# A change to a kernel

A Trainium2 kernel in Tile. Each change is traced through the code before it is run; then its result is given, and at the end why.

## The inputs

From the reference program:

~~~python
D_MODEL = 1024
BATCH = 1
SEQ = 256
DEPTH = 1
GLA_HEADS = 4
GLA_DK = 64
GLA_DV = 128
GLA_GATE_RANK = 16
GLA_GATE_TEMP = 16.0
GLA_CHUNK = 64
SWA_HEADS = 8
SWA_KV_HEADS = 2
SWA_HEAD_DIM = 64
SWA_WINDOW = 128
SWA_BLOCK = 128
PEER_HEADS = 8
PEER_N_KEYS = 128
PEER_N_EXPERTS = PEER_N_KEYS * PEER_N_KEYS
PEER_QUERY_DIM = 256
PEER_TOPK = 16
PEER_TOKEN_BLOCK = 128
RMS_EPS = 1e-6
GLA_QK_WIDTH = GLA_HEADS * GLA_DK
GLA_WIDTH = GLA_HEADS * GLA_DV
SWA_WIDTH = SWA_HEADS * SWA_HEAD_DIM
SWA_KV_WIDTH = SWA_KV_HEADS * SWA_HEAD_DIM
MIX_WIDTH = GLA_WIDTH + SWA_WIDTH
IN_WIDTH = 2 * GLA_QK_WIDTH + GLA_WIDTH + GLA_GATE_RANK + GLA_WIDTH + SWA_WIDTH + 2 * SWA_KV_WIDTH
DEPTH_2 = 2
N_HEADS = 8
HEAD_DIM = D_MODEL // N_HEADS
Q_LORA = 256
KV_LORA = 128
IDX_HEADS = 8
IDX_DIM = 64
IDX_TOPK_MAX = 256
N_KV_GROUPS = 2
HEADS_PER_GROUP = N_HEADS // N_KV_GROUPS
CMP_LEN = 32
CMP_STRIDE = 16
CMP_HID = 256
SLC_BLK = 64
N_SLC_MAX = 16
WIN = 512
D_FF = 4 * D_MODEL
Q_BLK = 128
def setup_inputs(seed=0):
    out = dict(first_inputs(seed))
    for name, value in second_inputs(seed + 1).items():
        if name != "x":
            out[name + "_2"] = value
    return out
def setup_inputs(seed=0):
    import zlib
    import numpy as np
    out = dict(_drawn_inputs(seed))
    spreads = {}
    factors = {'norm2_g': 3.291,
     'b_gla_alpha': 2.944,
     'gla_norm_g': 3.818,
     'swa_norm_g': 3.269,
     'g_attn_2': 2.708,
     'g_mlp_2': 15.709,
     'a_g_q_lat_2': 3.11,
     'a_g_kv_lat_2': 8.0,
     'a_g_k_idx_2': 3.164,
     'g_kv_shared_2': 200.0,
     'cmp_pos_k_2': 28.37,
     'g_final_2': 175.449,
     'cmp_pos_v_2': 64.0}
    for name, (base, spread) in spreads.items():
        noise = np.random.default_rng([zlib.crc32(name.encode()), seed]).standard_normal(out[name].shape)
        drawn = base * np.exp(spread * noise) if base else spread * noise
        out[name] = __import__('jax').numpy.asarray(drawn.astype(out[name].dtype))
    for name, factor in factors.items():
        out[name] = (out[name] * factor).astype(out[name].dtype)
    return out
~~~

## The kernel

This version passes the check below. Parts that the changes do not touch are left out, as marked.

~~~python
import itertools
from contextlib import ExitStack
import numpy as np
import concourse.bass as bass
import concourse.tile as tile
from concourse import mybir
F32 = mybir.dt.float32
F32R = mybir.dt.float32r
F16 = mybir.dt.float16
U32 = mybir.dt.uint32
AF = mybir.ActivationFunctionType
ALU = mybir.AluOpType
# ... lines 13 to 15 left out
P = 128
T = 256
D = 1024
KC = D // P
EPS = 1e-6
# ... lines 21 to 24 left out
def weight_order():
# ... lines 26 to 28 left out
    o += [("peer_u", (e,), 1024) for e in range(P)] + [("peer_v", (e,), 1024) for e in range(P)]
# ... lines 30 to 35 left out
class Kernel:
    def __init__(self, ctx, tc, ins):
        self.tc, self.nc, self.ins = tc, tc.nc, ins
        self.ctx = ctx
        self.cpool = ctx.enter_context(tc.tile_pool(name="consts", bufs=1))
        self.ring = ctx.enter_context(tc.tile_pool(name="ring", bufs=1))
        self.small = ctx.enter_context(tc.tile_pool(name="small", bufs=4))
        self.psum = ctx.enter_context(tc.tile_pool(name="psum", bufs=8, space=PSUM))
# ... lines 44 to 47 left out
        self.order, self.used, self.raw, self.made = weight_order(), 0, [], []
        self.ahead, self.calm, self.big = 2, 1, None
        self.first_big = [p[:2] for p in self.order].index(("a_w_o", (1,)))
    def ps(self):
        return self.psum.tile([P, 512], F32, name="ps", tag="ps", bufs=8)
    def fetch(self, count):
        while len(self.raw) < min(self.used + count, len(self.order)):
            n = len(self.raw)
            name, idx, cols = self.order[n]
            src = self.ins[name]
            for i in idx:
                src = src[i]
            big = self.big is not None and n >= self.first_big and (n - self.first_big) % 2 == 0
# ... lines 61 to 63 left out
            self.raw.append((pool, raw[:, :cols]))
    def prefetch(self, count):
        self.fetch(count)
        while len(self.made) < min(self.used + count, len(self.order)):
            (pool, raw), self.raw[len(self.made)] = self.raw[len(self.made)], None
            hi, lo = (pool.tile([P, 1024], F32R, name=f"w_{s}", tag=f"w_{s}", bufs=3) for s in ("hi", "lo"))
            cols = raw.shape[-1]
            self.split(raw, hi[:, :cols], lo[:, :cols])
            self.made.append((hi, lo))
    def weight(self, name, *idx, last=False):
        n = self.used
        assert self.order[n][:2] == (name, idx), (self.order[n], name, idx)
        self.prefetch(1 if last else 1 + self.ahead)
        if last:
            self.fetch(1 + self.ahead)
        self.used += 1
        w, self.made[n] = self.made[n], None
        return w
# ... lines 82 to 84 left out
        return t
    def bcast_row(self, pool, src, n, name, **kw):
        return self.load(pool, bass.AP(tensor=src.tensor, offset=src.offset, ap=[[0, P], [1, n]]), [P, n], name, **kw)
    def sumsq(self, src, out, scale=1.0):
        n = src.shape[-1]
        junk = self.small.tile([P, 512], F32, name="sq_junk", tag="sq_junk", bufs=1)
        self.nc.scalar.activation(junk[:, :n], src, AF.Square, scale=scale, accum_out=out)
    def power(self, v, n):
        r = self.small.tile([P, 8], F32, name="rstd_r")
        self.nc.gpsimd.tensor_tensor(out=r[:, :n], in0=v, in1=self.mhalf[:, :n], op=ALU.pow)
        return r[:, :n]
    def rstd(self, ssq, n, cols):
        v = self.small.tile([P, 4], F32, name="rstd_v")
        self.nc.vector.tensor_scalar(v[:, :cols], ssq, 1.0 / n, EPS, op0=ALU.mult, op1=ALU.add)
        return self.power(v[:, :cols], cols)
    def x_meansq(self, x=None, eps=EPS, tts=(0, 1)):
        nc = self.nc
        x = self.x if x is None else x
        n = len(tts)
        s = self.small.tile([P, 2, 2], F32, name="x_ssq")[:, :n]
        for i, tt in enumerate(tts):
            for h in range(2):
                self.sumsq(x[:, tt, h * 512:(h + 1) * 512], s[:, i, h:h + 1])
        v = self.small.tile([P, 2], F32, name="x_ms")[:, :n]
        nc.vector.tensor_tensor(out=v, in0=s[:, :, 0], in1=s[:, :, 1], op=ALU.add)
        nc.vector.tensor_scalar(v, v, 1.0 / D, eps, op0=ALU.mult, op1=ALU.add)
        return v
    def pair(self, pool, name, n=KC):
        return tuple(pool.tile([P, n, T], F32R, name=f"{name}_{s}") for s in ("hi", "lo"))
    def transposes(self, src, evac, chunks=range(0, KC, 2)):
        for k in chunks:
            p = self.ps().rearrange("p (k t) -> p k t", k=2)
            for kk in range(2):
                for tt in range(2):
                    self.nc.tensor.transpose(p[:, kk, tt * P:(tt + 1) * P],
                                             src[:, tt, (k + kk) * P:(k + kk + 1) * P], self.ident)
            evac(k, p)
    def x_T(self, gains, src=None):
        nc = self.nc
        def evac(k, p):
            for g, (hi, lo) in gains:
                for kk in range(2):
                    c = g[:, k + kk:k + kk + 1]
                    nc.scalar.activation(hi[:, k + kk], p[:, kk], AF.Copy, scale=c)
# ... lines 129 to 144 stand in the diff
            nc.scalar.activation(full[:, 0], p[:, 0], AF.Identity, scale=g[:, 0:1], bias=s[:, 0:1])
            nc.vector.tensor_scalar(full[:, 1], p[:, 1], g[:, 1:2], s[:, 1:2], op0=ALU.mult, op1=ALU.add)
            self.split(full, hi[:, k:k + 2], lo[:, k:k + 2])
    def split_T(self, src, out, chunks):
        hi, lo = out
        self.transposes(src, lambda k, p: self.split(p, hi[:, k:k + 2], lo[:, k:k + 2]), chunks)
    def split(self, src, hi, lo):
        self.nc.scalar.copy(hi, src)
        return self.nc.vector.tensor_tensor(out=lo, in0=src, in1=hi.bitcast(F32), op=ALU.subtract)
    def mm3(self, out, lhsT, rhs, start, stop):
        nc = self.nc
        nc.tensor.matmul(out, lhsT[0], rhs[0], start=start, stop=False)
        nc.tensor.matmul(out, lhsT[0], rhs[1], start=False, stop=False)
        nc.tensor.matmul(out, lhsT[1], rhs[0], start=False, stop=stop)
    def stationary_steps(self, name, tiles, hT, evac):
        tiles = list(tiles)
        for j0 in range(0, len(tiles), 2):
            js = tiles[j0:j0 + 2]
            p = self.ps().rearrange("p (j t) -> p j t", j=2)
            for i, j in enumerate(js):
                hi, lo = self.weight(name, *(j if isinstance(j, tuple) else (j,)))
                for k in range(KC):
                    s = slice(k * P, (k + 1) * P)
                    self.mm3(p[:, i], (hi[:, s], lo[:, s]), (hT[0][:, k], hT[1][:, k]), k == 0, k == KC - 1)
                if i < len(js) - 1:
                    yield
            evac(js, p[:, :len(js)])
            yield
    def stationary(self, name, tiles, hT, evac, fill=lambda: None):
        for _ in self.stationary_steps(name, tiles, hT, evac):
            fill()
    def moving_steps(self, name, chunks, hT, evac, calm=None):
        p = [[self.ps() for _ in range(2)] for _ in range(2)]
# ... lines 178 to 206 stand in the diff
            self.nc.vector.tensor_add(self.x[:, tt, s], self.x[:, tt, s], p)
        else:
            self.nc.vector.scalar_tensor_tensor(self.x[:, tt, s], p, scale[:, tt:tt + 1], self.x[:, tt, s],
                                                op0=ALU.mult, op1=ALU.add)
    def col_to_row(self, col, n):
        p = self.ps()
        for k in range(n // P):
            self.nc.tensor.transpose(p[:, k * P:(k + 1) * P], col[:, k:k + 1].to_broadcast([P, P]), self.ident)
        return p[:, :n]
    def gated_add(self, pool, out, x, p, gate):
        t = pool.tile([P, 512], F32, name="gated", tag="gated", bufs=2)
        self.nc.vector.tensor_mul(t, p, gate)
        self.nc.vector.tensor_add(out, x, t)
    def ada_dot(self, pool, j, bufs):
        nc = self.nc
        w = pool.tile([P, D], F32, name="w_ada", tag="w_ada", bufs=bufs)
        nc.sync.dma_start(w, self.ins["w_ada"][j])
        junk = pool.tile([P, D], F32, name="ada_junk", tag="ada_junk", bufs=1)
        nc.vector.scalar_tensor_tensor(junk, w, 1.0, self.cact, op0=ALU.mult, op1=ALU.mult,
                                       accum_out=self.mod[:, j:j + 1])
    def late_modulation(self, w, c):
        nc = self.nc
        src = self.ins["c"]
        nc.sync.dma_start(c, bass.AP(tensor=src.tensor, offset=src.offset, ap=[[0, P], [1, D]]))
        nc.scalar.activation(c, c, AF.Silu)
        yield
        for k in range(KC):
            j, t = 5 * KC + k, w[k // 4][:, k % 4]
            nc.sync.dma_start(t, self.ins["w_ada"][j])
            yield
            nc.vector.scalar_tensor_tensor(t, t, 1.0, c, op0=ALU.mult, op1=ALU.mult, accum_out=self.mod[:, j:j + 1])
        m = self.mod_col(5)
        nc.vector.tensor_add(m, m, self.b_ada[:, 5 * KC:])
    def modulation(self, pool, which, bufs=3):
        nc = self.nc
        for s in which:
            for k in range(KC):
                self.ada_dot(pool, s * KC + k, bufs)
            m = self.mod[:, s * KC:(s + 1) * KC]
            nc.vector.tensor_add(m, m, self.b_ada[:, s * KC:(s + 1) * KC])
    def first_products(self, tmp, g12, hT):
        nc, ins = self.nc, self.ins
        b_ada = self.b_ada
        nc.sync.dma_start(self.ident, ins["c_ident"])
        for tt in range(2):
# ... lines 252 to 254 left out
        b1 = tmp.tile([P, KC], F32, name="b_scale")
        nc.vector.tensor_scalar(b1, b_ada[:, KC:2 * KC], 1.0, None, op0=ALU.add)
        r = self.power(self.x_meansq(), 2)
        diag = tmp.tile([P, 2, P], F32, name="diag_r")
        for tt in range(2):
            nc.vector.tensor_scalar(diag[:, tt], self.ident, r[:, tt:tt + 1], None, op0=ALU.mult)
        out = [self.ps().rearrange("p (j t) -> p j t", j=2) for _ in range(4)]
        px = [self.ps().rearrange("p (k t) -> p k t", k=2) for _ in range(KC // 2)]
        def columns(k):
            self.ada_dot(tmp, KC + k, 8)
            self.ada_dot(tmp, k, 8)
            gs, shift = self.mod[:, KC + k:KC + k + 1], self.mod[:, k:k + 1]
            nc.vector.scalar_tensor_tensor(gs, gs, b1[:, k:k + 1], g12[:, 0, k:k + 1], op0=ALU.add, op1=ALU.mult)
            nc.vector.tensor_add(shift, shift, b_ada[:, k:k + 1])
# ... lines 269 to 271 left out
        def products(k):
            full = tmp.tile([P, T], F32, name="h_full", tag="h_full", bufs=2)
            nc.scalar.activation(full, px[k // 2][:, k % 2], AF.Identity, scale=self.mod[:, KC + k:KC + k + 1],
                                 bias=self.mod[:, k:k + 1])
            self.split(full, hT[0][:, k], hT[1][:, k])
            hi, lo = self.weight("w_in_a", k)
            for j in range(8):
                s = slice(j * P, (j + 1) * P)
                self.mm3(out[j // 2][:, j % 2], (hi[:, s], lo[:, s]), (hT[0][:, k], hT[1][:, k]),
                         k == 0 and j % 2 == 0, k == KC - 1 and j % 2 == 1)
        columns(0)
        for k in range(KC):
            if k < KC - 1:
                columns(k + 1)
            products(k)
        return out
    def mod_col(self, s):
        return self.mod[:, s * KC:(s + 1) * KC]
    def scale_gain(self, s, gain):
        m = self.mod_col(s)
        self.nc.vector.scalar_tensor_tensor(m, m, 1.0, gain, op0=ALU.add, op1=ALU.mult)
        return m
    def gate_row(self, pool, s, name, scale=1.0, tag=None):
        row = pool.tile([P, 4, D], F32, name=name, tag=tag)[:, 0] if tag else pool.tile([P, D], F32, name=name)
        for h in range(2):
            p = self.col_to_row(self.mod_col(s)[:, 4 * h:4 * h + 4], 512)
            self.nc.scalar.activation(row[:, h * 512:(h + 1) * 512], p, AF.Copy, scale=scale)
        return row
    def mixer(self, hpool, dpool, x_dram):
        nc, ins, tc = self.nc, self.ins, self.tc
        with tc.tile_pool(name="mix", bufs=1) as pool:
            self.x = pool.tile([P, 2, D], F32, name="x_res")
            c = ins["c"]
            self.cact = pool.tile([P, D], F32, name="c_act")
            nc.sync.dma_start(self.cact, bass.AP(tensor=c.tensor, offset=c.offset, ap=[[0, P], [1, D]]))
            nc.scalar.activation(self.cact, self.cact, AF.Silu)
            self.mod = self.cpool.tile([P, 48], F32, name="mod")
            self.b_ada = self.cpool.tile([P, 48], F32, name="b_ada")
            hT = self.pair(hpool, "hT")
            g12 = pool.tile([P, 2, KC], F32, name="norm_g")
            with tc.tile_pool(name="mod_h", bufs=1, side="right", reuse_waits="tile") as tmp:
                first = self.first_products(tmp, g12, hT)
            qT = pool.tile([P, 2, T], F32, name="gq")
            kT = pool.tile([P, 2, T], F32, name="gk")
            sqT = pool.tile([P, 4, T], F32, name="sq")
            skT = pool.tile([P, T], F32, name="sk")
            svT = pool.tile([P, T], F32, name="svT")
            alr = pool.tile([16, T], F32, name="alr")
            v = pool.tile([P, 2, 512], F32, name="gv")
            r = pool.tile([P, 2, 512], F32, name="gr")
            y = pool.tile([P, 2, D], F32, name="ycat")
            def evac(js, p):
                for i, j in enumerate(js):
                    q = p[:, i]
                    if j == 0:
                        nc.vector.tensor_copy(alr, q[:16])
                    elif j < 3:
                        nc.scalar.activation(qT[:, j - 1], q, AF.Copy, scale=0.125)
                    elif j < 5:
                        nc.vector.tensor_copy(kT[:, j - 3], q)
                    elif j == 5:
                        nc.scalar.copy(skT, q)
                    elif j == 6:
                        nc.scalar.copy(svT, q)
                    else:
                        nc.scalar.activation(sqT[:, j - 7], q, AF.Copy, scale=0.125)
            def evac_m(tt, h, p):
                if h == 0:
                    nc.vector.tensor_copy(v[:, tt], p)
                else:
                    nc.scalar.activation(r[:, tt], p, AF.Silu)
            with tc.tile_pool(name="gla", bufs=2, side="right", reuse_waits="tile") as gp:
                evac((0, 1), first[0])
                a = self.gla_log_decay(gp, alr)
                for i in range(1, 4):
                    evac((2 * i, 2 * i + 1), first[i])
                sq = self.stationary_steps("w_in_s", range(3), hT, lambda js, p: evac([8 + j for j in js], p))
                vr = self.moving_steps("w_in_m", range(KC), hT, evac_m)
                with tc.tile_pool(name="swa", bufs=1) as sp:
                    swa = self.swa_steps(sp, sqT, skT, svT, y)
                    self.modulation(pool, (2,))
                    order = iter((sq, sq, sq, swa, vr, swa, vr, swa, vr, swa, vr, swa, vr, swa, vr, vr, vr))
                    def fill(count=2):
                        for g in itertools.islice(order, count):
                            next(g)
                    S, S01 = self.gla_scores(gp, a, qT, kT, fill)
                    fill(99)
                yT = self.pair(hpool, "hT")
                self.split_T(y, yT, (4, 6))
                self.gla_out(gp, S, S01, v, r, y)
            gate1 = self.gate_row(pool, 2, "gate1")
            self.bias_rows(dpool)
            self.modulation(pool, (4, 3))
# ... lines 365 to 377 stand in the diff
    def gla_log_decay(self, gp, alr):
        nc, ins = self.nc, self.ins
        wal = self.load(gp, ins["w_gla_alpha"], [16, T], "wal", bufs=1)
        bal = self.bcast_row(gp, ins["b_gla_alpha"], T, "bal", bufs=1)
        a = gp.tile([P, 2, T], F32, name="log_a", bufs=1)
        z = gp.tile([P, 2, T], F32, name="z", bufs=1)
        e = gp.tile([P, 2, T], F32, name="ez", bufs=1)
        p = self.ps().rearrange("p (t c) -> p t c", t=2)
        for tt in range(2):
            nc.tensor.matmul(p[:, tt], alr[:, tt * P:(tt + 1) * P], wal, start=True, stop=True)
        nc.vector.tensor_add(z, p, bal[:, None, :].to_broadcast([P, 2, T]))
        nc.vector.scalar_tensor_tensor(e, z, -1.0, z, op0=ALU.mult, op1=ALU.min)
        nc.scalar.activation(e, e, AF.Exp)
        nc.scalar.activation(e, e, AF.Ln, bias=1.0)
        nc.vector.scalar_tensor_tensor(a, z, 0.0, e, op0=ALU.min, op1=ALU.subtract)
        return a
    def gla_scores(self, gp, a, qT, kT, fill):
        nc, ins = self.nc, self.ins
        seg = self.load(gp, ins["c_seg"], [P, 9, P], "seg", bufs=1)
        mask = self.load(gp, ins["c_gmask"], [P, 8, P], "gmask", bufs=1)
        S = [gp.tile([P, 2, 2, P], F32, name=f"gS{h}", bufs=1) for h in range(2)]
        S01 = [gp.tile([P, 2, P], F32, name=f"gSx{h}", bufs=1) for h in range(2)]
        for h in range(2):
            nc.gpsimd.memset(S[h], 0.0)
        def scores(h, ks, qs, pairs):
            ps = self.ps().rearrange("p (c i t) -> p c i t", c=2, i=2)
            rr = slice(h * 64, h * 64 + 64)
            for n, (c, c2) in enumerate(pairs):
                for i in range(2):
                    nc.tensor.matmul(ps[:, n, i], ks[rr, i, c * P:(c + 1) * P], qs[rr, i, c2 * P:(c2 + 1) * P],
                                     start=True, stop=True)
            return ps
        def keep(level, ks, qs):
            m = mask[:, level].bitcast(U32)[:, None, :].to_broadcast([P, 4, P])
            for h in range(2):
                ps = scores(h, ks, qs, ((0, 0), (1, 1)))
                nc.vector.copy_predicated(S[h].rearrange("p c i t -> p (c i) t"), m,
                                          ps.rearrange("p c i t -> p (c i) t"))
        def decayed(lv):
            pe = self.ps().rearrange("p (i t) -> p i t", i=2)
            for i in range(2):
                for c in range(2):
                    m = seg[:, lv] if lv < 7 else seg[:, 7 + c]
                    nc.tensor.matmul(pe[:, i, c * P:(c + 1) * P], a[:, c, i * P:(i + 1) * P], m, start=True, stop=True)
            ex = gp.tile([P, 2, T], F32, name="gex")
# ... lines 423 to 441 left out
    def gla_out(self, gp, S, S01, v, r, y):
        nc, ins = self.nc, self.ins
        gn = self.bcast_row(gp, ins["gla_norm_g"], 512, "gla_g", bufs=1)
        for tt in range(2):
            nc.vector.tensor_mul(r[:, tt], r[:, tt], gn)
        for tt in range(2):
            po = self.ps().rearrange("p (h d) -> p h d", h=4)
            for h in range(4):
                i, hh = divmod(h, 2)
                if tt == 1:
                    nc.tensor.matmul(po[:, h], S01[hh][:, i], v[:, 0, h * P:(h + 1) * P], start=True, stop=False)
                nc.tensor.matmul(po[:, h], S[hh][:, tt, i], v[:, tt, h * P:(h + 1) * P], start=(tt == 0), stop=True)
            ssq = self.small.tile([P, 4], F32, name="gssq")
            for h in range(4):
                self.sumsq(po[:, h], ssq[:, h:h + 1])
            rs = self.rstd(ssq, P, 4)
            for h in range(4):
                s = slice(h * P, (h + 1) * P)
                nc.vector.scalar_tensor_tensor(y[:, tt, s], po[:, h], rs[:, h:h + 1], r[:, tt, s],
                                               op0=ALU.mult, op1=ALU.mult)
    def swa_steps(self, sp, sqT, skT, svT, y):
# ... lines 463 to 471 left out
        for tt in range(2):
# ... lines 473 to 508 left out
        def values(b):
            po = self.ps().rearrange("p (h d) -> p h d", h=8)
            for h in range(8):
                kv = h // 4
                for ch in range(b + 1):
                    nc.tensor.matmul(po[:, h], probs_T[b][:, ch, h], sv[:, ch, kv * 64:(kv + 1) * 64],
                                     start=(ch == 0), stop=(ch == b))
            o = sp.tile([P, 8, 64], F32, name=f"swa_o{b}")
            nc.vector.tensor_tensor(out=o, in0=po, in1=dens[b][:, :, None].to_broadcast([P, 8, 64]), op=ALU.mult)
# ... lines 518 to 522 left out
        for stage, b in ((scores, 0), (scores, 1), (transposed, 0), (values, 0), (transposed, 1), (values, 1)):
            stage(b)
            yield
    def experts(self, hpool, pool, gpool, hT, x_dram):
        nc, ins, tc = self.nc, self.ins, self.tc
        parts = hpool.tile([P, 4, T], F16, name="slot_parts")
        acts = [pool.tile([P, 16, T], F32, name=f"acts{o}", tag=f"acts{o}") for o in range(5)]
        def up(o, i, fill=lambda: None):
            p = self.ps().rearrange("p (e t) -> p e t", e=2)
            for j in range(2):
                hi, lo = self.weight("peer_u", 16 * o + 2 * i + j)
                for k in range(KC):
                    s = slice(k * P, (k + 1) * P)
                    self.mm3(p[:, j], (hi[:, s], lo[:, s]), (hT[0][:, k], hT[1][:, k]), k == 0, k == KC - 1)
                fill()
            nc.scalar.activation(acts[o][:, 2 * i:2 * i + 2], p, AF.Gelu)
        def gate(half, t0):
            ts = slice(t0, t0 + 8)
            A = gp.tile([P, P, 8], F16, name="oh_row", bufs=2)
            nc.vector.tensor_tensor(out=A, in0=iota.rearrange("p h e t -> p (h e) t"),
                                    in1=parts[:, 3, None, ts].to_broadcast([P, P, 8]), op=ALU.is_equal)
            B0 = gp.tile([P, 64, 8], F16, name="oh_col")
            nc.vector.tensor_tensor(out=B0, in0=iota[:, half],
                                    in1=parts[:, 2, None, ts].to_broadcast([P, 64, 8]), op=ALU.is_equal)
            B = gp.tile([P, 2, 64, 8], F16, name="oh_gate", bufs=2)
            nc.vector.tensor_tensor(out=B, in0=B0[:, None].to_broadcast([P, 2, 64, 8]),
                                    in1=parts[:, :2, None, ts].to_broadcast([P, 2, 64, 8]), op=ALU.mult)
            p = self.ps().rearrange("p (t e) -> p t e", t=8)
            for t in range(8):
                for n in range(2):
                    nc.tensor.matmul(p[:, t], A[:, :, t], B[:, n, :, t], start=(n == 0), stop=(n == 1))
            for q in range(4):
                a = acts[4 * half + q][:, :, ts]
                nc.vector.tensor_tensor(out=a, in0=a, in1=p[:, :, 16 * q:16 * q + 16].rearrange("p t e -> p e t"),
                                        op=ALU.mult)
        po = []
        def down(o, i):
            if not po:
                po.extend([[self.ps() for _ in range(2)] for _ in range(2)])
            first = o == i == 0
            for j0, n in ((0, 2), (2, 2)) if first else ((0, 4),):
                if first and j0 == 0:
                    w = gp.tile([P, 4, T], F32R, name="w_act_first")
                else:
                    w = hpool.tile([P, KC, T], F32R, name="w_act", tag=("hT_hi", "hT_lo")[i % 2], bufs=1)
                e = 4 * i + j0
# ... lines 569 to 575 stand in the diff
            def fill():
                nonlocal credit
                credit += 1.3
                while steps and credit >= steps[0][0] / 2:
                    cost, step = steps.pop(0)
                    credit -= cost
                    step()
                credit = min(credit, 2.0)
            with tc.manual_schedule(engines={mybir.EngineType.DVE}):
                self.route(rp, hT, parts, steps, fill)
                for n in range(32):
                    up(n // 8, n % 8, fill)
            assert not steps, steps
        gp = gpool()
        acts += [gp.tile([P, 16, T], F32, name=f"acts{o}", tag=f"acts{o}") for o in range(5, 8)]
        iota = gp.tile([P, 2, 64, 8], F16, name="iota_t")
        nc.gpsimd.iota(iota, pattern=[[64, 2], [1, 64], [0, 8]], base=0, channel_multiplier=0,
                       allow_small_or_imprecise_dtypes=True)
        for n in range(32):
            if n:
                gate(0, 8 * n)
            up(4 + n // 8, n % 8)
            if n == 0:
                gate(0, 0)
        for n in range(16):
            if n:
                gate(1, 16 * n)
                gate(1, 16 * n + 8)
            down(n // 4, n % 4)
            if n == 0:
                gate(1, 0)
                gate(1, 8)
        for n in range(16):
            lo = down(4 + n // 4, n % 4)
            if n == 2:
                free = [pool.tile([P, 4, D], F32, name="w_ada_late", tag=f"acts{o}") for o in range(3)]
                late = self.late_modulation(free[:2], free[2][:, 0])
            if n >= 2:
                with tc.issue_after(lo.ins):
                    next(late, None)
            if n == 13:
                gate2 = self.gate_row(gp, 5, "gate2", 1.0 / GATE_SCALE, tag="acts5")
        x = []
        for tt in range(2):
            for h in range(2):
                x.append(gp.tile([P, 512], F32, name="x_old", tag=("oh_row", "oh_gate")[tt], bufs=2))
                nc.sync.dma_start(x[-1], x_dram[tt][:, h * 512:(h + 1) * 512])
        return po, x, gate2
    def route(self, rp, hT, parts, steps, fill):
# ... lines 625 to 633 left out
        def top16(rows):
            for src, vals, idx in rows:
                nc.vector.max(out=vals[:, :8], in_=src)
            for src, vals, idx in rows:
                nc.vector.max_index(out=idx[:, :8], in_max=vals[:, :8], in_values=src)
            for src, vals, idx in rows:
                nc.vector.match_replace(out=src, in_to_replace=vals[:, :8], in_values=src, imm_value=-3e38)
            for src, vals, idx in rows:
                nc.vector.max(out=vals[:, 8:], in_=src)
            for src, vals, idx in rows:
                nc.vector.max_index(out=idx[:, 8:], in_max=vals[:, 8:], in_values=src)
        def first(n):
            h, side = divmod(n, 2)
            top16([(s_all[:, tt, n], top[:, tt, side, h], topi[:, tt, side, h]) for tt in range(2)])
        def second(h):
            rows = []
            for tt in range(2):
# ... lines 651 to 653 left out
                rows.append((cand.rearrange("p a b -> p (a b)"), best[:, tt, h], besti[:, tt, h]))
            top16(rows)
        waiting = []
        def scores(n, q):
            side = n % 2
            ps = self.ps().rearrange("p (t n) -> p t n", t=4)
            for tt in range(2):
                nc.tensor.matmul(ps[:, tt], q[:, tt * P:(tt + 1) * P], keys[:, side], start=True, stop=True)
            nc.scalar.copy(s_all[:, :, n], ps[:, :2])
            steps.append((2.0, lambda: first(n)))
            if side == 1:
                steps.append((4.0, lambda: second(n // 2)))
        def queries(js, p):
            q = rp.tile([P, 2, T], F32, name="pq", bufs=2)
            nc.scalar.copy(q, p)
            waiting.append((js, q))
            if len(waiting) == 2:
                flush()
        def flush():
            js, q = waiting.pop(0)
            for i, j in enumerate(js):
                scores(j, q[:, i])
        self.stationary("w_peer_q", range(16), hT, queries, fill)
# ... lines 677 to 686 left out
        def lookup(tt, side):
            oh = rp.tile([P, 8, 16, 16], F32, name="lookup", bufs=2)
            flat = oh.rearrange("p h s a -> p (h s) a")
            rank = rankf[:, tt, side].rearrange("p h s -> p (h s)")[:, :, None].to_broadcast([P, P, 16])
            key = topf[:, tt, side, :, None, :].to_broadcast([P, 8, 16, 16])
            out = nat[:, side, tt].rearrange("p h s -> p (h s)")
# ... lines 693 to 706 left out
        def to_slots(w):
# ... lines 708 to 710 left out
            if w < 2:
                nc.scalar.copy(parts[:, 3 - w], p)
                return
            nc.scalar.activation(parts[:, 0], p, AF.Copy, scale=GATE_SCALE)
            nc.vector.scalar_tensor_tensor(parts[:, 1], p, GATE_SCALE, parts[:, 0], op0=ALU.mult, op1=ALU.subtract)
        steps.extend(((0.5, exps), (0.6, lambda: ranks(0)), (0.6, lambda: ranks(1))))
        looks = [lookup(tt, side) for tt in range(2) for side in range(2)]
        steps.extend((2.3, looks[i][n]) for n in range(3) for i in (0, 1))
        steps.append((1.0, softmax))
        steps.extend((2.3, looks[i][n]) for n in range(3) for i in (2, 3))
        steps.extend((0.3, lambda w=w: to_slots(w)) for w in (2, 0, 1))
    def run(self, out):
        nc, ins, tc = self.nc, self.ins, self.tc
        pool = lambda name, **kw: tc.tile_pool(name=name, bufs=1, reuse_waits="tile", **kw)
        with ExitStack() as late:
            dpool = self.ctx.enter_context(pool("dram", space=DRAM))
            with pool("h") as hpool:
                x_dram = dpool.tile([2, P, D], F32, name="x_mid")
                hT = self.mixer(hpool, dpool, x_dram)
                with pool("acts") as apool:
                    gpool = lambda: late.enter_context(pool("gates", side="right"))
                    po, x_old, gate2 = self.experts(hpool, apool, gpool, hT, x_dram)
# ... lines 733 to 735 left out
            h2 = self.pair(xpool, "hT")
            self.distance_bias(xpool)
            with pool("block_end") as ep:
                fg = self.bcast_row(ep, ins["final_g"], D, "final_g")
                xp = ep.tile([P, 2, D], F32, name="x_pre")
                for tt in range(2):
                    for h in range(2):
                        s = slice(h * 512, (h + 1) * 512)
                        self.gated_add(ep, xp[:, tt, s], x_old[2 * tt + h], po[tt][h], gate2[:, s])
# ... lines 745 to 750 left out
                ms, var = self.x_meansq(xp), self.x_meansq(xg, 0.0)
                r = self.power(ms, 2)
                for tt in range(2):
                    nc.scalar.activation(self.x[:, tt], xg[:, tt], AF.Copy, scale=r[:, tt:tt + 1])
                nc.vector.reciprocal(ms, ms)
                nc.vector.tensor_mul(var, var, ms)
# ... lines 757 to 765 left out
    def bias_rows(self, dpool):
        nc, ins, tc = self.nc, self.ins, self.tc
        self.bias_dram = dpool.tile([8, P, 384], F32, name="bias_dram")
        with tc.tile_pool(name="rel", bufs=1, side="right", reuse_waits="tile") as tmp:
            rb = tmp.tile([33, 8], F32, name="rel_bias")
            nc.vector.memset(rb[32:33], NEG)
            nc.sync.dma_start(rb[:32], ins["rel_bias"])
            oh = self.load(tmp, ins["c_bucket"], [33, 384], "bucket")
            p = self.ps()
            nc.tensor.matmul(p[:8, :384], rb, oh, start=True, stop=True)
            row = tmp.tile([8, 384], F32, name="bias_row")
# ... lines 777 to 783 left out
    def softmax_rows(self, L, mx, weight=None, floor=None):
        nc = self.nc
        n = L.shape[1]
        if floor is None:
# ... lines 788 to 793 left out
        if floor is not None:
            nc.vector.tensor_scalar(den, den, 1e-30, None, op0=ALU.max)
        nc.vector.reciprocal(den, den)
        if weight is not None:
            nc.vector.tensor_mul(den, den, weight)
# ... lines 799 to 805 left out
    def rows_T(self, pool, L):
        nc = self.nc
        out = []
        for ch in range(L.shape[2] // P):
# ... lines 810 to 814 left out
            out.append(pT.rearrange("p h q -> p (h q)"))
        return out
    def latent_attention(self, xpool, hT, var):
        nc, ins, tc = self.nc, self.ins, self.tc
        with tc.tile_pool(name="dsa", bufs=1, reuse_waits="tile") as pool:
# ... lines 820 to 825 left out
            rx = self.power(var, 2)
            eps = self.small.tile([P, 2], F32, name="lat_eps")
            nc.vector.tensor_scalar(eps, var, EPS, None, op0=ALU.mult)
            pr = [self.ps() for _ in range(2)]
            for k2 in range(4):
                hi, lo = self.weight("a_w_in", k2, last=k2 > 1)
                for kk in range(2):
                    k = 2 * k2 + kk
                    s = slice(kk * 456, (kk + 1) * 456)
                    for tt in range(2):
                        t = slice(tt * P, (tt + 1) * P)
                        self.mm3(pr[tt][:, :456], (hT[0][:, k, t], hT[1][:, k, t]), (hi[:, s], lo[:, s]),
# ... lines 838 to 847 left out
            parts = ((0, 256), (256, 128), (384, 64))
            ms = self.small.tile([P, 2, 3], F32, name="lat_ms")
            for tt in range(2):
                for i, (s0, n) in enumerate(parts):
                    self.sumsq(pr[tt][:, s0:s0 + n], ms[:, tt, i:i + 1], n ** -0.5)
            nc.vector.tensor_tensor(out=ms, in0=ms, in1=eps[:, :, None].to_broadcast([P, 2, 3]), op=ALU.add)
            r = self.power(ms.rearrange("p t i -> p (t i)"), 6)
# ... lines 855 to 869 left out
            def proj(w, n, evac):
                for j in range(0, n, 2):
# ... lines 872 to 876 left out
                    evac(j, p)
# ... lines 878 to 880 left out
            for qb in range(2):
# ... lines 882 to 885 left out
                for half, h0 in itertools.product(range(2), range(0, 8, 2 * per)):
# ... lines 887 to 889 left out
                    for i, h in enumerate(heads):
# ... lines 891 to 894 left out
                    for i, h in enumerate(heads):
                        nc.vector.scalar_tensor_tensor(w, rl[:, i], widx[:, qb, h:h + 1], prev, op0=ALU.mult, op1=ALU.add)
                        prev = w
                keepers.append(w)
# ... lines 899 to 915 left out
            for h0 in (0, 4):
                for qb in (1, 0):
                    S = P * (qb + 1)
                    per = 512 // S
                    for i0 in range(h0, h0 + 4, per):
                        p = biased.pop((qb, i0), None)
                        if p is None:
# ... lines 923 to 927 left out
            self.prefetch(5)
            olT = pool.tile([P, 8, T], F32, name="o_latT")
            oT = self.pair(xpool, "hT")
            for h0 in (0, 4):
                for qb in (1, 0):
# ... lines 933 to 938 left out
                    po = self.ps()
                    for ch, pT in enumerate(self.rows_T(pool, L)):
                        nc.tensor.matmul(po, lat[:, ch, 256:384], pT, start=(ch == 0), stop=(ch == qb))
                    nc.scalar.copy(olT[:, h0:h0 + 4, qb * P:(qb + 1) * P], po.rearrange("p (h q) -> p h q", h=4))
# ... lines 943 to 948 left out
    def mlp(self, xpool, layer, gain):
        nc, ins, tc = self.nc, self.ins, self.tc
        with tc.tile_pool(name="mlp", bufs=1, reuse_waits="tile") as pool:
            hT = self.pair(xpool, "hT")
            self.x_T([(self.gains[:, gain], hT)])
            rx2 = self.small.tile([P, 2], F32, name="x_rms2")
            nc.vector.reciprocal(rx2, self.x_meansq())
            u = self.pair(pool, "u", 32)
            def evac(js, p):
                j = slice(js[0][1], js[0][1] + 2)
                r = pool.tile([P, 2, T], F32, name="mlp_r", tag="mlp_r", bufs=2)
                nc.scalar.activation(r, p, AF.Relu)
                nc.scalar.activation(u[0][:, j], r, AF.Square)
                sq = pool.tile([P, 2, T], F32, name="mlp_sq", tag="mlp_sq", bufs=2)
                nc.vector.tensor_mul(sq, r, r)
                nc.vector.tensor_tensor(out=u[1][:, j], in0=sq, in1=u[0][:, j].bitcast(F32), op=ALU.subtract)
            self.stationary("w_up", [(layer, j) for j in range(32)], hT, evac)
            self.moving("w_down", [(layer, k) for k in range(32)], u, lambda tt, h, p: self.add_to_x(tt, h, p, rx2))
    def sparse_attention(self, xpool):
        nc, ins, tc = self.nc, self.ins, self.tc
        with tc.tile_pool(name="nsa", bufs=1, reuse_waits="tile") as pool:
            hkv, hq = self.pair(xpool, "hT"), self.pair(pool, "h_q")
            self.x_T([(self.gains[:, 2], hkv), (self.gains[:, 3], hq)])
            rx = self.power(self.x_meansq(), 2)
# ... lines 973 to 1002 left out
            self.stationary("w_kv_s", range(8), hkv, lambda js, p: [evac_k(j, p[:, i]) for i, j in enumerate(js)])
            pv = [self.ps() for _ in range(2)]
            for k2 in range(4):
                hi, lo = self.weight("w_kv_m", k2)
                for kk in range(2):
                    k = 2 * k2 + kk
                    s = slice(kk * 512, (kk + 1) * 512)
# ... lines 1010 to 1015 left out
            for i in range(2):
                pc = self.ps()[:, :256]
                for l4 in range(8):
                    w = self.weight("cmp_w1", i, l4)
# ... lines 1020 to 1053 left out
            oT = self.pair(xpool, "hT")
            def scores(n):
# ... lines 1056 to 1068 left out
                self.softmax_rows(L, mx, weight=gate(g, 1 + br)[:, qb])
            def transposed(n):
                weights_T[n] = self.rows_T(pool, weights.pop(n))
            def values(n):
# ... lines 1073 to 1075 left out
                po = sums[g, qb]
                for ch, pT in enumerate(weights_T.pop(n)):
                    nc.tensor.matmul(po, vs[:, ch, (2 * br + g) * P:(2 * br + g + 1) * P], pT,
                                     start=(br == 0 and ch == 0), stop=False)
                if br == 1:
                    nc.tensor.matmul(po, vc[g], cmp_T[g, qb], start=False, stop=True)
                    o = po.rearrange("p (h q) -> p h q", h=4)
# ... lines 1083 to 1113 left out
            def evac_q(js, p):
                for i, j in enumerate(js):
# ... lines 1116 to 1123 left out
                elif js[0] == 6:
# ... lines 1125 to 1128 left out
            for n in range(8):
# ... lines 1130 to 1135 left out
                elif n == 2:
# ... lines 1137 to 1139 left out
    def pair_cols(self, pool, name, n):
        return tuple(pool.tile([P, n], F32R, name=f"{name}_{s}") for s in ("hi", "lo"))
    def finish(self, out):
        nc, tc = self.nc, self.tc
        with tc.tile_pool(name="fin", bufs=1) as pool:
            g = self.bcast_row(pool, self.ins["g_final"], D, "g_fin")
            r = self.power(self.x_meansq(), 2)
# ... lines 1147 to 1153 left out
def _constants():
# ... lines 1155 to 1158 left out
    for m in GLA_LEVELS:
# ... lines 1160 to 1163 left out
        seg.append(same & np.where(s1, (second[:, None] == 1) & (u <= t), (second[:, None] == 0) & (u > t)))
        mask.append(same & (second[:, None] == 0) & s1)
    seg.append(i[:, None] > i[None, :])
    seg.append(i[:, None] <= i[None, :])
    mask.append(i[:, None] == i[None, :])
# ... lines 1169 to 1182 left out
def _arrays(inp):
# ... lines 1184 to 1205 left out
    a["peer_v"] = g["peer_v"].reshape(P, P, D).transpose(1, 0, 2)
# ... lines 1207 to 1246 left out
~~~

## The check

Each version is built for the chip and then run in the instruction-level simulator with its race detector on. The run must end, and the outputs must be finite and agree with the reference within bounds. A version can fail by a data race, a semaphore race, a deadlock, NaN or inf, wrong values, a read of memory that it has not written, or a refusal by the build. The simulator fills memory that was never written with NaN and refuses most reads of bytes that still belong to an earlier tile. Tile gives a tile its slot at its first write; tiles of one tag take their slots in the order in which the code first writes them, while other ready work may be reordered; a deadlock over slots is found when the kernel is built.

## Change 1, to the kernel above

~~~diff
--- before.py
+++ after.py
@@ -129,16 +129,28 @@
                     nc.vector.scalar_tensor_tensor(lo[:, k + kk], p[:, kk], c, hi[:, k + kk].bitcast(F32),
                                                    op0=ALU.mult, op1=ALU.subtract)
         self.transposes(self.x if src is None else src, evac)
-    def modulated_T(self, pool, gs, shift, out):
+    def modulated_T(self, pool, steps, gs, shift, out):
         nc = self.nc
         hi, lo = out
         xr = pool.tile([P, 2, D], F32, name="x_normed")
-        ps = [self.ps().rearrange("p (k t) -> p k t", k=2) for _ in range(KC // 2)]
-        for tt in range(2):
-            r = self.power(self.x_meansq(tts=(tt,)), 1)
+        ps = []
+        def meansq(tt):
+            ms = self.x_meansq(tts=(tt,))
+            return self.power(ms, 1)
+        def norm(tt, r):
             nc.vector.tensor_scalar(xr[:, tt], self.x[:, tt], r, None, op0=ALU.mult)
             for k in range(KC):
+                if tt == 0 and k % 2 == 0:
+                    ps.append(self.ps().rearrange("p (k t) -> p k t", k=2))
                 nc.tensor.transpose(ps[k // 2][:, k % 2, tt * P:(tt + 1) * P], xr[:, tt, k * P:(k + 1) * P], self.ident)
+        r = {}
+        for tt, h in steps:
+            if (tt, h) == (1, 0):
+                r[0] = meansq(0)
+            elif (tt, h) == (1, 1):
+                norm(0, r[0])
+        norm(1, meansq(1))
+        self.prefetch(2)
         for k, p in zip(range(0, KC, 2), ps):
             full = pool.tile([P, 2, T], F32, name="h_full", tag="h_full", bufs=2)
             g, s = gs[:, k:k + 2], shift[:, k:k + 2]
@@ -178,29 +190,35 @@
         for n, c in enumerate(chunks):
             idx = c if isinstance(c, tuple) else (c,)
             w = self.weight(name, *idx, last=n >= len(chunks) - (calm or self.calm))
-            self.moving_step(p, (hT[0][:, idx[-1]], hT[1][:, idx[-1]]), n, len(chunks), w, evac)
-            yield
+            last = self.moving_step(p, (hT[0][:, idx[-1]], hT[1][:, idx[-1]]), n, len(chunks), w)
+            if n < len(chunks) - 1:
+                yield
+            for tt, h in last:
+                evac(tt, h, p[tt][h])
+                yield tt, h
     def moving(self, name, chunks, hT, evac):
         for _ in self.moving_steps(name, chunks, hT, evac):
             pass
-    def moving_step(self, p, x, k, n, w, evac):
+    def moving_step(self, p, x, k, n, w):
         if k == n - 2:
             self.held = x, w
-            return
+            return ()
         passes = ((0, 0), (0, 1), (1, 0))
+        parts = {k: (x, w)} if k < n - 1 else {k - 1: self.held, k: (x, w)}
+        def products(tt, h, kk, a, b):
+            x, w = parts[kk]
+            self.nc.tensor.matmul(p[tt][h], x[a][:, tt * P:(tt + 1) * P], w[b][:, h * 512:(h + 1) * 512],
+                                  start=(kk == 0 and a == 0 and b == 0), stop=(kk == n - 1 and a == 1))
         if k < n - 1:
-            parts = {k: (x, w)}
-            todo = [(tt, h, k, a, b) for tt in range(2) for a, b in passes for h in range(2)]
-        else:
-            parts = {k - 1: self.held, k: (x, w)}
-            todo = [(tt, h, kk, a, b) for tt in range(2) for h in range(2) for kk in (k - 1, k) for a, b in passes]
-        for tt, h, kk, a, b in todo:
-            x, w = parts[kk]
-            stop = kk == n - 1 and a == 1
-            self.nc.tensor.matmul(p[tt][h], x[a][:, tt * P:(tt + 1) * P], w[b][:, h * 512:(h + 1) * 512],
-                                  start=(kk == 0 and a == 0 and b == 0), stop=stop)
-            if stop and evac is not None:
-                evac(tt, h, p[tt][h])
+            for tt, (a, b), h in itertools.product(range(2), passes, range(2)):
+                products(tt, h, k, a, b)
+            return ()
+        def banks():
+            for tt, h in itertools.product(range(2), range(2)):
+                for kk, (a, b) in itertools.product((k - 1, k), passes):
+                    products(tt, h, kk, a, b)
+                yield tt, h
+        return banks()
     def add_to_x(self, tt, h, p, scale=None):
         s = slice(h * 512, (h + 1) * 512)
         if scale is None:
@@ -365,13 +383,15 @@
             half = lambda h: slice(h * 512, (h + 1) * 512)
             steps = self.moving_steps("w_out", W_OUT_ORDER, yT, lambda tt, h, p: self.gated_add(
                 pool, self.x[:, tt, half(h)], self.x[:, tt, half(h)], p, gate1[:, half(h)]), 3)
-            for n, _ in enumerate(steps):
-                if n == 3:
-                    self.split_T(y, yT, (0, 2))
             self.scale_gain(4, g12[:, 1])
-            hT = self.pair(hpool, "hT")
-            with tc.tile_pool(name="mod_h2", bufs=1, side="right", reuse_waits="tile") as tmp:
-                self.modulated_T(tmp, self.mod_col(4), self.mod_col(3), hT)
+            with tc.manual_schedule(engines={mybir.EngineType.DVE, mybir.EngineType.Activation}):
+                for n in range(7):
+                    next(steps)
+                    if n == 3:
+                        self.split_T(y, yT, (0, 2))
+                hT = self.pair(hpool, "hT")
+                with tc.tile_pool(name="mod_h2", bufs=1, side="right", reuse_waits="tile") as tmp:
+                    self.modulated_T(tmp, steps, self.mod_col(4), self.mod_col(3), hT)
             for tt in range(2):
                 nc.sync.dma_start(x_dram[tt], self.x[:, tt])
         return hT
@@ -569,7 +589,8 @@
                 lo = self.split(acts[o][:, e:e + n], w[:, :n], w[:, n:2 * n])
                 for j in range(n):
                     e = 16 * o + 4 * i + j0 + j
-                    self.moving_step(po, (w[:, j], w[:, n + j]), e, P, self.weight("peer_v", e, last=e == P - 1), None)
+                    for _ in self.moving_step(po, (w[:, j], w[:, n + j]), e, P, self.weight("peer_v", e, last=e == P - 1)):
+                        pass
             return lo
         with tc.tile_pool(name="route", bufs=1, side="right", reuse_waits="tile") as rp:
             steps, credit = [], 0.0
~~~

### Trace

1. The diff, hunk by hunk.
   - `modulated_T`: takes `steps`, drains it, and puts the first mean square between bank evacuations. Four `ps` banks are now made inside `norm(0, …)`. `self.prefetch(2)` is added (tags `w_hi`, `w_lo`).
   - `moving_steps`: `evac` moves out of `moving_step`, and the last chunk yields once per bank.
   - `moving_step`: loses `evac`; it returns `()` or the generator `banks()`.
   - `mixer`: seven `next(steps)`, then `modulated_T` drains the rest, under `manual_schedule` for DVE and Activation.
   - `down`: iterates over the result of `moving_step`, banks `po`.

2. Matmul order in `moving_step`. For k < n-2, `itertools.product(range(2), passes, range(2))` gives tt, then pass, then h, which is the old list's order. The last chunk gives tt, h, then chunks k-1 and k, then passes, also as before. `start` holds only at kk = 0 with a = b = 0. `stop` holds at kk = n-1 with a = 1, which is the last pass `(1, 0)`, once per bank. `parts` for the last trip is `{k - 1: self.held, k: (x, w)}`, and `held` is set at k = n-2. Each of the four accumulators is a whole `[P, 512]` fp32 tile, 2 KiB, so a `start` in one bank clears no other group's bits. The arithmetic is unchanged provided that `banks()` is exhausted.

3. Who exhausts it? In `down`, e = 0..125 runs the eager branch and returns `()`. e = 126 stores `held` and returns `()`. e = 127 returns the generator, and `for _ in … : pass` runs all four banks. `po` is complete there.

4. `w_out` in `mixer`. `W_OUT_ORDER` is not printed, but yT has KC = 8 chunks. Trips n = 0..6 yield once each, so `for n in range(7): next(steps)` ends just after the held chunk. The `n == 3` split keeps its place. `for tt, h in steps` then receives (0,0), (0,1), (1,0), (1,1) and exhausts the generator. At (1,0) `meansq(0)` reads x[:, 0], whose halves were both written by the evacuations of (0,0) and (0,1). At (1,1) `norm(0, r[0])` runs, and afterwards `norm(1, meansq(1))`. Every read follows its writer in code order.

5. PSUM count there. The four moving banks plus four `ps` tiles made in `norm(0)` make eight against `bufs=8`. The two tiles from `split_T(y, yT, (0, 2))` were evacuated earlier in code order, with their split on ACT and DVE placed before anything that awaits the new four. No cycle over banks appears.

6. Weight slots at `self.prefetch(2)`, with calm 3 and `bufs=3`. At chunk 4, `prefetch(3)` makes 4, 5, 6. Chunks 5 and 6 make nothing new. Chunk 7 makes itself in chunk 4's slot. The added call makes two more, in the slots of chunks 5 and 6. Chunk 6 is read by the products of bank (1,1), which precede the call in code and depend on no later split. The fixed DVE and ACT order therefore does not wait on itself here.

7. Who else drives `moving_steps`? `moving` uses a `for`, so it drains whatever number of yields there is. The remaining user is `vr = self.moving_steps("w_in_m", range(KC), hT, evac_m)`, driven by a hand-written count: `order = iter((sq, sq, sq, swa, vr, swa, vr, swa, vr, swa, vr, swa, vr, swa, vr, vr, vr))`, with `next(g)` for each entry. Does the count still fit? The tuple holds three `sq`, then six `swa, vr` pairs, then two more `vr`: `vr` is stepped 8 times.

8. Yields before the change: one per chunk, 8 in all. On the eighth `next`, `moving_step(…, 7, 8, w, evac)` ran all four banks and all four `evac` calls ahead of its yield. So 8 sufficed.
   Yields now: n = 0..6 give 7. The eighth `next` enters n = 7, calls `self.weight` and obtains `banks()`. It then runs six matmuls for (0,0), calls `evac(0, 0, p[0][0])`, and stops at `yield tt, h`. Completion needs three further steps and a closing one, eleven yields in total. The tuple has no more `vr`, and `fill(99)` merely ends when `order` does.

9. Can anything else advance `vr`? It is a local of `mixer`, and only `order` holds it. `gla_scores` receives `fill`, not `vr`; its unprinted lines can only consume `order` sooner. The printed lines of `mixer` after `fill(99)`, among them `split_T(y, yT, (4, 6))` and `gla_out(gp, S, S01, v, r, y)`, do not step `vr`. The diff has no hunk on the `order` line. The suspended generator is simply dropped; no assertion guards it.

10. What is missing. `evac_m` is the sole writer before `gla_out`: h = 0 writes `v[:, tt]` with `tensor_copy`, and h = 1 writes `r[:, tt]` with Silu. Only (0,0) ran, so `v[:, 0]` is written. `v[:, 1]`, `r[:, 0]` and `r[:, 1]` are not. The final contributions to banks (0,1), (1,0), (1,1) are also never issued, though nothing reads those banks.

11. First reads. `gla_out` begins with `nc.vector.tensor_mul(r[:, tt], r[:, tt], gn)` for tt = 0 and 1. `r` comes from the `mix` pool as `[P, 2, 512]` and this is its first access of any kind, an instruction that reads it as an input. No other line writes `r` beforehand. Then, for tt = 1, the matmul takes `v[:, tt, …]` as its moving operand, equally unwritten. The bytes are either never filled (NaN) or some earlier tile's leftovers, which the simulator refuses.

12. Is weight bookkeeping upset? The eighth `next` does call `self.weight("w_in_m", 7, last=True)`, so `used` advances through all eight and the assertion on order holds. `held` is overwritten by the `w_out` pass. No assertion stops the build before the read.

13. Weighing. The hunks' own new code, the interleaving in `modulated_T`, the fixed order on two engines and the added prefetch, traces sound on the printed lines. The fault is in an unchanged caller: 8 steps given to a generator that now needs more. It is certain on every schedule, and it is met in the first mixer, before the rewritten `w_out` pass. The forecast is a read of never-written `r` (then `v[:, 1]`) in `gla_out`. NaN in the outputs would be the consequence if that read itself were let through.

Verdict before the run: it reads memory that it has not written, or goes out of bounds (chance of passing: 3 in 100).

### Result

The version read memory that it had not written, or went out of bounds.

~~~text
RuntimeError: Attempt to read data for sbuf tensor gr_511 (id: 101) accessed memory that's uninitialized
~~~

## Trying a fix

Steps 7 to 11 found this. The message's `gr_511` is the tile `r`, named `gr`, which `gla_out` multiplies first. The `order` tuple must supply eleven `vr` entries instead of eight; a twelfth would raise StopIteration inside `fill`.

~~~diff
--- before.py
+++ after.py
@@ -369,5 +369,5 @@
                     swa = self.swa_steps(sp, sqT, skT, svT, y)
                     self.modulation(pool, (2,))
-                    order = iter((sq, sq, sq, swa, vr, swa, vr, swa, vr, swa, vr, swa, vr, swa, vr, vr, vr))
+                    order = iter((sq, sq, sq, swa, vr, swa, vr, swa, vr, swa, vr, swa, vr, swa, vr, vr, vr, vr, vr, vr))
                     def fill(count=2):
                         for g in itertools.islice(order, count):
~~~

Seven `vr` steps cover chunks 0 to 6, and four more each finish and evacuate one bank, so all of `v` and `r` is written before `gla_out`. `fill(99)` reaches the new entries whatever the earlier fills take. The four accumulators may stay live slightly longer beside the score tiles, a small PSUM risk. The larger risk is a fault in the rewritten `w_out` pass, whose fixed order the build may not have proved; it traces sound. Chance of passing: 88 in 100.

The patched version passed the check.

The run confirms that `gr` is written before `gla_out` reads it, and that eleven `vr` steps suffice; the patched version was not run on a chip. The patch cures the fault: the missing products and evacuations are now issued, and no part of the change is given up. It does not prove the `w_out` interleaving or the added `prefetch(2)` separately, as no run tested either alone. The printed lines show no other hand-counted caller to mend.

## Why change 1 failed

The deciding rule comes from the code: a generator runs only as far as it is stepped. Before the change one yield per chunk protected these lines, because all four `evac` calls ran ahead of the last of them.

A chip would be harmed too (not run): the Silu writes to `r` and the write of `v[:, 1]` are never issued, so `gla_out` would use whatever bytes lay there.

The trace in hindsight. One detail of step 6 is wrong: at chunk 4 `prefetch(3)` makes only chunk 6, since the calls at chunks 2 and 3 had already made 4 and 5; the slots it names and its conclusion hold. Steps 7 and 8 decided the case, and step 11 named the unwritten read that the message bears out.

The results bear out step 9, that nothing else steps `vr` to its end. Step 11's second unwritten tile, `v[:, 1]`, has the same cause; the patched version writes it on an added step. That version leaves the `w_out` interleaving, the bank count and `prefetch(2)` of steps 4 to 6 as they were, and it passed the check. Step 4 takes eight chunks from `yT`, as `W_OUT_ORDER` is not printed.

To carry over. When a change makes a generator yield more often, find every caller that steps it by a hand-written count, including callers outside the diff, and recount whether the last step still reaches every write that later code reads.
